# A change to a kernel

A Trainium2 kernel in Tile. Each change is traced through the code before it is run; then its result is given, and at the end why.

## The reference

~~~python
import numpy as np
def setup_inputs():
    batch, seq_len, vocab = 8, 1024, 8192
    logits = np.random.randn(batch, seq_len, vocab).astype(np.float32)
    labels = np.random.randint(0, vocab, (batch, seq_len)).astype(np.int32)
    return {
        "logits": logits,
        "labels": labels,
    }
def reference(logits: np.ndarray, labels: np.ndarray) -> np.ndarray:
    logits_max = np.max(logits, axis=-1, keepdims=True)
    exp_logits = np.exp(logits - logits_max)
    softmax = exp_logits / np.sum(exp_logits, axis=-1, keepdims=True)
    batch, seq_len, vocab = logits.shape
    one_hot = np.zeros_like(logits)
    batch_idx = np.arange(batch)[:, None]
    seq_idx = np.arange(seq_len)[None, :]
    one_hot[batch_idx, seq_idx, labels] = 1.0
    return (softmax - one_hot).astype(np.float32)
import numpy as _np_drawn
_drawn = setup_inputs
def setup_inputs():
    _np_drawn.random.seed(115843249)
    return _drawn()
~~~

## The kernel

This version passes the check below.

~~~python
from contextlib import ExitStack
import concourse.bass as bass
import concourse.tile as tile
from concourse import mybir
from concourse._compat import with_exitstack
P = 128
G = 2
SLOTS = 3
LOADS = "rwrrrrrhhhhhhhhhhhhhhhhhhhhrrrrr"
STORES = "rrrrhhhhhhhhhhhhhhhhhhhhrrrrrrwr"
@with_exitstack
def kernel_body(
    ctx: ExitStack,
    tc: tile.TileContext,
    logits: bass.AP,
    labels: bass.AP,
    out: bass.AP,
):
    nc = tc.nc
    fp32 = mybir.dt.float32
    i32 = mybir.dt.int32
    i16 = mybir.dt.int16
    Act = mybir.ActivationFunctionType
    Alu = mybir.AluOpType
    x_nv = logits.flatten_outer_dims()
    o_nv = out.flatten_outer_dims()
    N, V = x_nv.shape
    T = N // P
    B = T // G
    lab_bp = labels.rearrange("a b -> (a b)").rearrange("(b q) -> b q", q=G * P)
    x_b = x_nv.rearrange("(b p j) v -> b p j v", p=P, j=G)
    o_b = o_nv.rearrange("(b p j) v -> b p j v", p=P, j=G)
    const = ctx.enter_context(tc.tile_pool(name="const", bufs=1))
    psum = ctx.enter_context(tc.tile_pool(name="psum", bufs=1, space=bass.MemoryType.PSUM))
    X = const.tile([P, SLOTS, G, V], fp32)
    lab_raw = const.tile([B, G * P], labels.dtype)
    lab_f = const.tile([B, G, P], fp32)
    ident = const.tile([B, B], fp32)
    lab = const.tile([P, G, B], fp32)
    m, s, r = (const.tile([P, T], fp32, name=n) for n in ("m", "s", "r"))
    iota = psum.tile([P, V], i16)
    lab_ps = iota[:].bitcast(fp32)[:, :T].rearrange("p (j b) -> p j b", j=G)
    with tc.tile_critical():
        sem = tc.alloc_semaphore
        got = [[sem(f"got{i}{q}") for q in range(2)] for i in range(SLOTS)]
        put = [[sem(f"put{i}{q}") for q in range(2)] for i in range(SLOTS)]
        lab_got, dve, act, pe, pool = (sem(n) for n in ("lab_got", "dve", "act", "pe", "pool"))
        count = {}
        def run(engine, waits, counter, method, **operands):
            waits = list(dict.fromkeys(waits))
            for w in waits[:-1]:
                engine.wait_ge(*w)
            instruction = getattr(engine, method)(**operands)
            for w in waits[-1:]:
                instruction._wait_ge(*w)
            step = 16 if method == "dma_start" else 1
            instruction.then_inc(counter, step)
            count[counter.name] = count.get(counter.name, 0) + step
            return counter, count[counter.name]
        w_raw = run(nc.scalar, [], lab_got, "dma_start", out=lab_raw[:], in_=lab_bp)
        w = run(nc.gpsimd, [], pool, "memset", ap=ident[:], constant=0.0)
        w_ident = run(
            nc.gpsimd, [w], pool, "affine_select",
            out=ident[:], in_=ident[:], compare_op=Alu.not_equal, fill=1.0,
            base=0, pattern=[[-1, B]], channel_multiplier=1,
        )
        made = X[:, SLOTS - 1, G - 1, :].bitcast(i16)[:, :V]
        w_made = run(
            nc.gpsimd, [], pool, "iota", out=made, pattern=[[1, V]], base=0, channel_multiplier=0
        )
        step = mybir.dt.size(labels.dtype) // 4
        lab32 = lab_raw[:].bitcast(i32).rearrange("b (p j s) -> b j p s", j=G, s=step)
        w_lab = run(nc.vector, [w_raw], dve, "tensor_copy", out=lab_f[:], in_=lab32[:, :, :, 0])
        for j in range(G):
            w = run(
                nc.tensor, [w_ident, w_lab], pe, "transpose",
                out=lab_ps[:, j, :], in_=lab_f[:, j, :], identity=ident[:],
            )
        w_turned = run(nc.vector, [w], dve, "tensor_copy", out=lab[:], in_=lab_ps)
        w_iota = run(
            nc.vector, [w_turned, w_made], dve, "tensor_scalar",
            out=iota[:].bitcast(i32), in0=made.bitcast(i32), scalar1=0, scalar2=None, op0=Alu.bitwise_or,
        )
        every, rows = slice(0, P), slice(0, G)
        PIECES = {
            "r": [(every, slice(j, j + 1)) for j in range(G)],
            "h": [(slice(i, P, 2), rows) for i in range(2)],
            "w": [(every, rows)],
        }
        def meets(a, b):
            sets = [[set(range(*d.indices(n))) for d, n in zip(p, (P, G))] for p in (a, b)]
            return all(x & y for x, y in zip(*sets))
        loaded, stored, finished = {}, {}, []
        last_made = [((every, slice(G - 1, G)), w_iota)]
        def load(b):
            loaded[b] = []
            before = stored.get(b - SLOTS, last_made if b == SLOTS - 1 else [])
            for q, piece in enumerate(PIECES[LOADS[b]]):
                ps, js = piece
                free = [w for other, w in before if meets(piece, other)]
                w = run(
                    nc.sync, free, got[b % SLOTS][q], "dma_start",
                    out=X[ps, b % SLOTS, js, :], in_=x_b[b, ps, js, :],
                )
                loaded[b].append((piece, w))
        def store(t):
            b, j = divmod(t, G)
            stored.setdefault(b, [])
            for q, piece in enumerate(PIECES[STORES[b]]):
                ps, js = piece
                if js.stop != j + 1:
                    continue
                w = run(
                    nc.scalar, [finished[t]], put[b % SLOTS][q], "dma_start",
                    out=o_b[b, ps, js, :], in_=X[ps, b % SLOTS, js, :],
                )
                stored[b].append((piece, w))
        def row(t):
            return X[:, t // G % SLOTS, t % G, :]
        def row_max(t):
            b, j = divmod(t, G)
            arrived = [w for piece, w in loaded[b] if meets(piece, (every, slice(j, j + 1)))]
            return run(
                nc.vector, arrived, dve, "tensor_reduce",
                out=m[:, t : t + 1], in_=row(t), axis=mybir.AxisListType.X, op=Alu.max, negate=True,
            )
        load(0)
        w_max = row_max(0)
        for t in range(T):
            x = row(t)
            label = lab[:, t % G, t // G : t // G + 1]
            w = run(
                nc.scalar, [w_max], act, "activation",
                out=x, in_=x, func=Act.Exp, bias=m[:, t : t + 1], scale=1.0, accum_out=s[:, t : t + 1],
            )
            w_sum = run(nc.vector, [w], dve, "reciprocal", out=r[:, t : t + 1], in_=s[:, t : t + 1])
            if t + 1 < T:
                if (t + 1) % G == 0:
                    load((t + 1) // G)
                w_max = row_max(t + 1)
            if t > 0:
                store(t - 1)
            n = 1 if t + 1 < T else 2
            cols = [slice(i * V // n, (i + 1) * V // n) for i in range(n)]
            scaled = [
                run(
                    nc.scalar, [w_sum], act, "activation",
                    out=x[:, c], in_=x[:, c], func=Act.Copy, bias=0.0, scale=r[:, t : t + 1],
                )
                for c in cols
            ]
            for c, w in zip(cols, scaled):
                w = run(
                    nc.vector, [w], dve, "scalar_tensor_tensor",
                    out=x[:, c], in0=iota[:, c], scalar=label, in1=x[:, c],
                    op0=Alu.is_equal, op1=Alu.subtract, reverse1=True,
                )
            finished.append(w)
        store(T - 1)
        for b in range(B - SLOTS, B):
            for _, w in stored[b]:
                nc.scalar.wait_ge(*w)
_INS = ['logits', 'labels']
_OUTS = [((8, 1024, 8192), 'float32')]
def kernel(**inputs):
    import numpy as _np
    import concourse.bacc as _bacc
    import concourse.tile as _tile
    from concourse import mybir as _mybir
    from concourse.bass_utils import run_bass_kernel_spmd as _run
    nc = _bacc.Bacc("TRN2", target_bir_lowering=False, num_devices=1)
    arrays, args = {}, []
    for name in _INS:
        a = _np.ascontiguousarray(inputs[name])
        if a.dtype.kind in "iu":
            a = a.astype(_np.int64)
        arrays[f"in_{name}_dram"] = a
        args.append(nc.dram_tensor(f"in_{name}_dram", a.shape, _mybir.dt.from_np(a.dtype), kind="ExternalInput").ap())
    for i, (shape, dtype) in enumerate(_OUTS):
        dt = _mybir.dt.from_np(_np.dtype(dtype))
        args.append(nc.dram_tensor(f"out_{i}_dram", shape, dt, kind="ExternalOutput").ap())
    with _tile.TileContext(nc) as tc:
        kernel_body(tc, *args)
    r = _run(nc, [arrays], core_ids=[0])
    got = tuple(r.results[0][f"out_{i}_dram"] for i in range(len(_OUTS)))
    return got[0]
~~~

## The check

Each version is built for the chip and then run in the instruction-level simulator with its race detector on. The run must end, and the outputs must be finite and agree with the reference within bounds. A version can fail by a data race, a semaphore race, a deadlock, NaN or inf, wrong values, a read of memory that it has not written, or a refusal by the build. The simulator fills memory that was never written with NaN and refuses most reads of bytes that still belong to an earlier tile. Tile gives a tile its slot at its first write; tiles of one tag take their slots in the order in which the code first writes them, while other ready work may be reordered; a deadlock over slots is found when the kernel is built. The race detector takes semaphore waits and drains, with what follows from them, as order. Queue order serves between TensorE's matmuls and transposes, except in the row-tile case below; on another engine it does not order a compute instruction's write after an earlier compute instruction's read, whatever the distance. It also counts as data races, when nothing orders them, two engines on one PSUM bank and 32-partition quadrant, reads included; two matmuls from different row tiles of one tiling mode into one bank and quadrant; and two Pool instructions in which different Q7 cores both read or both write the same 16 partitions, the cores being counted from each operand's start partition. A wait on an engine's compute instruction covers its earlier compute instructions. Most reads of SBUF or PSUM bytes last written under another tensor's name are refused, padding included.

## Change 1, to the kernel above

~~~diff
--- before.py
+++ after.py
@@ -6,8 +6,9 @@
 P = 128
 G = 2
 SLOTS = 3
-LOADS = "rwrrrrrhhhhhhhhhhhhhhhhhhhhrrrrr"
-STORES = "rrrrhhhhhhhhhhhhhhhhhhhhrrrrrrwr"
+POOL_COLS = 2048
+LOADS = "rwwrrrrhhhhhhhhhhhhhhhhhhhhhwwrr"
+STORES = "rrhrwhhhhhhhhhhhhhhhhhhhhwrrrrrr"
 @with_exitstack
 def kernel_body(
     ctx: ExitStack,
@@ -40,10 +41,13 @@
     m, s, r = (const.tile([P, T], fp32, name=n) for n in ("m", "s", "r"))
     iota = psum.tile([P, V], i16)
     lab_ps = iota[:].bitcast(fp32)[:, :T].rearrange("p (j b) -> p j b", j=G)
+    pool_iota = const.tile([P, POOL_COLS], i16)
+    one_hot = const.tile([P, POOL_COLS], mybir.dt.bfloat16)
     with tc.tile_critical():
         sem = tc.alloc_semaphore
         got = [[sem(f"got{i}{q}") for q in range(2)] for i in range(SLOTS)]
         put = [[sem(f"put{i}{q}") for q in range(2)] for i in range(SLOTS)]
+        done = [sem(f"done{i}") for i in range(SLOTS * G)]
         lab_got, dve, act, pe, pool = (sem(n) for n in ("lab_got", "dve", "act", "pe", "pool"))
         count = {}
         def run(engine, waits, counter, method, **operands):
@@ -67,6 +71,10 @@
         made = X[:, SLOTS - 1, G - 1, :].bitcast(i16)[:, :V]
         w_made = run(
             nc.gpsimd, [], pool, "iota", out=made, pattern=[[1, V]], base=0, channel_multiplier=0
+        )
+        w_pool = run(
+            nc.gpsimd, [], pool, "iota",
+            out=pool_iota[:], pattern=[[1, POOL_COLS]], base=0, channel_multiplier=0,
         )
         step = mybir.dt.size(labels.dtype) // 4
         lab32 = lab_raw[:].bitcast(i32).rearrange("b (p j s) -> b j p s", j=G, s=step)
@@ -134,6 +142,10 @@
                 out=x, in_=x, func=Act.Exp, bias=m[:, t : t + 1], scale=1.0, accum_out=s[:, t : t + 1],
             )
             w_sum = run(nc.vector, [w], dve, "reciprocal", out=r[:, t : t + 1], in_=s[:, t : t + 1])
+            w_hot = run(
+                nc.gpsimd, [w_turned, w_pool] if t == 0 else [w_pool], pool, "tensor_scalar",
+                out=one_hot[:], in0=pool_iota[:], scalar1=label, scalar2=None, op0=Alu.is_equal,
+            )
             if t + 1 < T:
                 if (t + 1) % G == 0:
                     load((t + 1) // G)
@@ -149,13 +161,20 @@
                 )
                 for c in cols
             ]
+            c = slice(0, POOL_COLS)
+            run(
+                nc.gpsimd, [w_hot, scaled[0]], done[t % (SLOTS * G)], "tensor_tensor",
+                out=x[:, c], in0=x[:, c], in1=one_hot[:], op=Alu.subtract,
+            )
             for c, w in zip(cols, scaled):
+                c = slice(max(c.start, POOL_COLS), c.stop)
                 w = run(
-                    nc.vector, [w], dve, "scalar_tensor_tensor",
+                    nc.vector, [w], done[t % (SLOTS * G)] if c.stop == V else dve, "scalar_tensor_tensor",
                     out=x[:, c], in0=iota[:, c], scalar=label, in1=x[:, c],
                     op0=Alu.is_equal, op1=Alu.subtract, reverse1=True,
                 )
             finished.append(w)
+            w_pool = w
         store(T - 1)
         for b in range(B - SLOTS, B):
             for _, w in stored[b]:
~~~

### Trace

1. The diff, hunk by hunk.
- Constants: `POOL_COLS = 2048`; new `LOADS` and `STORES` strings change the DMA pieces per block on `got` and `put`.
- Tiles: `pool_iota` [128, 2048] int16 and `one_hot` [128, 2048] bf16 in `const` (SBUF).
- Semaphores: six `done` counters, indexed `t % 6`.
- A second GpSimd `iota` writes `pool_iota`; its ticket is `w_pool`.
- Each trip: a GpSimd `tensor_scalar` writes `one_hot` from `pool_iota` and `label`.
- Each trip: a GpSimd `tensor_tensor` updates `x[:, 0:2048]` and increments `done[t % 6]`; the VectorE instruction shrinks to columns from 2048 and increments the same `done` when `c.stop == V`; `w_pool = w` keeps the last VectorE ticket.

2. Strings. N = 8192, T = 64, B = 32. `LOADS`: "rwwrrrr" is 7, the h run 21, "wwrr" 4, total 32. `STORES`: "rrhrw" 5, the h run 20, "wrrrrrr" 7, total 32. Block 2 now loads as "w": one piece over all partitions and both rows. It meets `last_made`, so it waits on `w_iota`, the VectorE read of `made`, which itself waited on `w_made`. The overwrite of slot 2 is ordered.

3. Space per partition. `X` is 3·2·8192·4 = 196608 bytes; `lab_raw` 256·8 = 2048; `lab_f` 1024; `ident` 128; `lab` 256; `m`, `s`, `r` 768. That is 200832. The new tiles add 4096 + 4096, giving 209024. The Trainium skill, "SBUF — State Buffer", gives about 208 KiB usable; the margin is about 3,800 bytes. It fits, narrowly.

4. Operands. `pool_iota`, `one_hot`, `lab` and `X` all lie in SBUF and start at partition 0; GpSimd never touches the PSUM `iota`. The values 0..2047 fit int16, and 0 and 1 are exact in bf16. Whether GpSimd takes an fp32 and a bf16 input in one `tensor_tensor`, the Trainium skill does not say. `pool_iota` is written by the `iota` that `w_pool` names before trip 0 reads it; `lab` is covered by `w_turned`; `one_hot` is written at ticket `w_hot` before the subtraction that waits on it.

5. `pool` counts. `memset` 1, `affine_select` 2, `made` 3, `pool_iota` 4; `w_hot` of trip t is 5 + t. Only GpSimd increments it. Trip 0 waits for `w_turned` and (pool, 4).

6. `done` counts. In trip 0, `run` records the GpSimd subtraction as (done0, 1), a ticket that is dropped, and the VectorE instruction as (done0, 2). So `finished[0]` and `w_pool` are (done0, 2). Can one increment alone meet it? The counter starts at 0, two instructions add 1 each, and no wait names the value 1. The value 2 needs both. The name `w_pool` holds a VectorE ticket, but its value counts both engines.

7. Write after read on `one_hot`. Trip 1's `tensor_scalar` overwrites `one_hot`, which trip 0's `tensor_tensor` read; queue order does not serve here. The wait is `[w_pool]` = (done0, 2), which by step 6 includes the completion of that read. In trip 30 the wait is (done5, 10), the ticket of trip 29, the fifth user of done5. `w_pool = w` closes it.

8. Reuse of `done`. Trip 6 increments done0 to 3 and 4. Could either arrive before a wait for 2 is met, and fill it? Both instructions wait on `scaled` of trip 6 (ScalarE), which follows `w_sum`, the Exp, `row_max(6)` and `load(3)`. `load(3)`, kind "r", waits on the matching pieces of `stored[0]`, also "r": row 0's load waits for (put[0][0], 16), and that store waited on `finished[0]`. So the store's wait on (done0, 2) lies before trip 6's increments. The other waiter, trip 1's `tensor_scalar`, has `pool` value 6; trip 6's GpSimd subtraction waits on pool 11, which covers it. Trip 7's use of done1 follows `load(3)` row 1, after (put[0][1], 16), after (done1, 2). For done0 both of trip 0's increments are complete before either of trip 6's starts, so the value 2 has one meaning.

9. Merged stores. Block 2 stores as "h": `js.stop` = 2, so both pieces issue at t = 5 and wait only on `finished[5]` = (done5, 2), yet read row 4 too. Is row 4's GpSimd write covered? (done5, 2) includes trip 5's GpSimd subtraction, which waited on `w_hot` of trip 5, which waited on (done4, 2): both writers of row 4. The chain holds. The same serves "w" at block 4 (t = 9, (done3, 4) over (done2, 4)) and block 25. For reuse, `load(5)` "r" meets both "h" pieces of block 2, so trip 10's increments of done4 come after (done5, 2) and hence after the wait on (done4, 2).

10. Trace order of `stored`. `load(b)` is traced in trip 2b − 1; `store` of row 2b − 5 was traced in trip 2b − 4. All pieces are present. Pairs: h after h takes the piece of equal parity; `load(7)` "h" waits on block 4's "w"; `load(28)` "w" on block 25's "w"; `load(29)` "w" on both "r" pieces of block 26. On `got[1][0]`, block 1 "w" gives 16 and block 4 row 0 gives 32, issued only after block 1's store landed. One DMA is in flight per semaphore, as the Trainium skill, "DMA: Bandwidth & Descriptors", demands.

11. Accesses to `x`. GpSimd writes columns 0..2047 after `scaled[0]`; VectorE writes 2048..8191 after the same ticket: disjoint bytes. In trip 63, `cols` is 0:4096 and 4096:8192; `scaled[0]` covers GpSimd's columns, which the second Copy does not touch. VectorE does 2048:4096 on `dve`, then 4096:8192 on done3. The final store waits on (done3, 22), trip 63 being the eleventh user; a wait on that instruction covers the engine's earlier one. The tail loop waits on blocks 29..31, all "r"; earlier stores were awaited by loads.

12. Deadlock. Trip t's `w_hot` needs trip t − 1's two finishers; those need `scaled` of t − 1, which on the ScalarE queue follows `store(t - 2)` waiting on `finished[t - 2]`. Every wait points to an earlier trip. Q7 cores: all GpSimd operands start at partition 0, so each core keeps its own 16 partitions.

13. Values. Labels below 2048 match `pool_iota` and subtract 1 on GpSimd; larger ones match `iota[:, c]` on VectorE, with the same `c` on both inputs. Each column is handled once.

14. Weighing. No fault certain on any schedule was found. The riskiest new access is the overwrite of `one_hot` and the merged stores resting on a counter fed by two engines; waiting only for the even value, `w_pool = w`, with the slot chain of steps 8 and 9, closes it. What remains is the mixed-dtype GpSimd operand, the margin of about 3,800 bytes, and the detector's treatment of a shared counter. The forecast is a pass.

Verdict before the run: it passes the check (chance of passing: 72 in 100).

### Result

The version passed the check. It also gave the right result on a Trainium2 chip.

## Why change 1 passed

A near version failed with a data race:

~~~text
RaceCondition: Single-core race (core 0)
READ(pool_iota_70) without proper synchronization with prior op WRITE(pool_iota_70) which is Pool instruction #9, but this READ is only synchronized with Pool instructions through #7.
Prior Instruction I-80 :  PL Iota out=[dt.int16@pool_iota_70_set:[[2048, 128], [1, 2048]]] pattern=[[1, 2048]] base=0 channel_multiplier=0  update:S[pool]++1
[cut]
~~~

From that version to this one:

~~~diff
--- before.py
+++ after.py
@@ -73,5 +73,5 @@
             nc.gpsimd, [], pool, "iota", out=made, pattern=[[1, V]], base=0, channel_multiplier=0
         )
-        run(
+        w_pool = run(
             nc.gpsimd, [], pool, "iota",
             out=pool_iota[:], pattern=[[1, POOL_COLS]], base=0, channel_multiplier=0,
@@ -143,6 +143,6 @@
             )
             w_sum = run(nc.vector, [w], dve, "reciprocal", out=r[:, t : t + 1], in_=s[:, t : t + 1])
-            run(
-                nc.gpsimd, [w_turned] if t == 0 else [], pool, "tensor_scalar",
+            w_hot = run(
+                nc.gpsimd, [w_turned, w_pool] if t == 0 else [w_pool], pool, "tensor_scalar",
                 out=one_hot[:], in0=pool_iota[:], scalar1=label, scalar2=None, op0=Alu.is_equal,
             )
@@ -164,5 +164,5 @@
             c = slice(0, POOL_COLS)
             run(
-                nc.gpsimd, [scaled[0]], done[t % (SLOTS * G)], "tensor_tensor",
+                nc.gpsimd, [w_hot, scaled[0]], done[t % (SLOTS * G)], "tensor_tensor",
                 out=x[:, c], in0=x[:, c], in1=one_hot[:], op=Alu.subtract,
             )
@@ -175,4 +175,5 @@
                 )
             finished.append(w)
+            w_pool = w
         store(T - 1)
         for b in range(B - SLOTS, B):
~~~

The most fragile place was the new chain on GpSimd alone: the `iota` writes `pool_iota`, the `tensor_scalar` reads it and writes `one_hot`, the `tensor_tensor` reads `one_hot`. The check takes semaphore waits as order. The Trainium skill, "GPSIMD Engine Reference", states that consecutive Pool instructions are not a barrier between Q7 cores.

The near version dropped the ticket of the second `iota`, and trip 0 waited on `[w_turned]` only. That wait reaches Pool through the transposes' `w_ident` but not the later `iota`, which matches the message: the read of `pool_iota_70` is synchronized only through Pool instruction #7, while the write, I-80, is #9. The reader is cut from the message; the `tensor_scalar` is the only instruction that reads `pool_iota`. Here `[w_turned, w_pool] if t == 0` waits for (pool, 4).

Two more waits close the loop; the failure without them is not shown. `[w_hot, scaled[0]]` puts the read of `one_hot` after its write. `w_pool = w` makes the next overwrite wait for an even `done` value, which needs both engines' increments.

The message is stricter than the skill page: the page's hazard concerns partitions that a different core wrote, and here each core keeps its own 16. Harm on a chip from the near version: not run.

The trace in hindsight. Steps 4 and 5 decided it: trip 0 waits for `w_turned` and (pool, 4), and the second is the wait that the near version lacked. Steps 6 and 7 closed the overwrite of `one_hot`. One sentence is false as written: step 12's "Every wait points to an earlier trip". `w_sum`, `scaled` and the GpSimd subtraction wait on tickets of their own trip. Every ticket still comes from an instruction earlier in the code, so the conclusion of no deadlock stands. Step 3 rested on the approximate limit of 208 KiB, and step 4 left the fp32 and bf16 inputs of the GpSimd `tensor_tensor` open. The build, the check and the chip run settle both for this kernel. The check also accepted the `done` counters fed by two engines, the last doubt of step 14.

To carry over. When a change adds a chain of GpSimd instructions through new SBUF tiles, check that waits or an explicit drain, or what follows from them, order each read after its writer and each overwrite after the last reader, even on one queue. A wait on another engine covers Pool only up to the Pool instruction that engine had waited on, directly or through other engines.
